# A change to a kernel

A Trainium2 kernel in raw Bass. Each change is traced through the code before it is run; then its result is given, and at the end why.

## The inputs

From the reference program:

~~~python
D_MODEL = 1024
BATCH = 1
SEQ = 128
DEPTH = 1
DEC_BATCH = 1
DEC_SEQ = 2048
PAST_LEN = 256
GRID_W = 64
CHUNK = 128
D_A = 1024
H_A = 4
DH_A = D_A // H_A
D_B = 1024
G_B = 4
DG_B = D_B // G_B
N_IF = 2 * 2 * H_A
N_IN = 5 * D_A + N_IF + 3 * D_B + 2 * D_MODEL
EPS = 1e-6
kernel_name = "hybrid_mlstm_gmlp_diffusion_step"
_drawn_inputs = setup_inputs
def setup_inputs(seed: int = 0) -> dict:
    key = jax.random.key(seed)
    ks = jax.random.split(key, 20)
    nrm = lambda k, shape, s: jax.random.normal(k, shape, jnp.float32) * s
    f_bias = jnp.linspace(3.0, 6.0, H_A, dtype=jnp.float32)
    b_if = jnp.stack([nrm(ks[9], (DEPTH, 2, H_A), 0.1),
                      f_bias + nrm(ks[10], (DEPTH, 2, H_A), 0.1)], axis=2)
    return {
        "x_prompt": nrm(ks[0], (BATCH, SEQ, D_MODEL), 1.0),
        "x_sample": nrm(ks[1], (DEC_BATCH, DEC_SEQ, D_MODEL), 1.0),
        "c": nrm(ks[2], (DEC_BATCH, D_MODEL), 1.0),
        "state_C": nrm(ks[3], (DEC_BATCH, DEPTH, 2, H_A, DH_A, DH_A), 0.5),
        "state_n": nrm(ks[4], (DEC_BATCH, DEPTH, 2, H_A, DH_A), 0.5),
        "state_m": nrm(ks[5], (DEC_BATCH, DEPTH, 2, H_A), 1.0),
        "c_ctx": nrm(ks[6], (D_MODEL,), 1.0),
        "norm_g": 1.0 + nrm(ks[7], (DEPTH, D_MODEL), 0.02),
        "w_ada": nrm(ks[8], (DEPTH, D_MODEL, 3 * D_MODEL), 0.5 * D_MODEL ** -0.5),
        "b_ada": nrm(ks[11], (DEPTH, 3 * D_MODEL), 0.02),
        "w_in": nrm(ks[12], (DEPTH, D_MODEL, N_IN), D_MODEL ** -0.5),
        "b_if": b_if,
        "g_sgu": 1.0 + nrm(ks[13], (DEPTH, D_B), 0.02),
        "w_s": nrm(ks[14], (DEPTH, G_B, CHUNK, CHUNK), CHUNK ** -0.5),
        "b_s": 1.0 + nrm(ks[15], (DEPTH, G_B, CHUNK), 0.1),
        "w_proj_a": nrm(ks[16], (DEPTH, D_A, D_MODEL), D_A ** -0.5),
        "w_proj_b": nrm(ks[17], (DEPTH, D_B, D_MODEL), D_B ** -0.5),
        "w_out": nrm(ks[18], (DEPTH, D_MODEL, D_MODEL), D_MODEL ** -0.5),
        "norm_f": 1.0 + nrm(ks[19], (D_MODEL,), 0.02),
    }
def setup_inputs(seed=0):
    import zlib
    import numpy as np
    out = dict(_drawn_inputs(seed))
    spreads = {}
    factors = {'state_C': 8.0,
     'state_n': 4.378,
     'state_m': 6.591,
     'g_sgu': 8.0,
     'b_s': 4.942,
     'norm_f': 2.84}
    for name, (base, spread) in spreads.items():
        noise = np.random.default_rng([zlib.crc32(name.encode()), seed]).standard_normal(out[name].shape)
        drawn = base * np.exp(spread * noise) if base else spread * noise
        out[name] = __import__('jax').numpy.asarray(drawn.astype(out[name].dtype))
    for name, factor in factors.items():
        out[name] = (out[name] * factor).astype(out[name].dtype)
    return out
~~~

## The kernel

This version passes the check below. Parts that the changes do not touch are left out, as marked.

~~~python
from contextlib import ExitStack
import concourse.bass as bass
from concourse import mybir
F32 = mybir.dt.float32
F32R = mybir.dt.float32r
ALU = mybir.AluOpType
ACT = mybir.ActivationFunctionType
P = 128
D = 1024
KT = D // P
H = 4
DH = D // H
HT = DH // P
N_IF = 2 * 2 * H
CTX = 1
LAT = 16
NC = CTX + LAT
TOK = NC * P
EPS = 1e-6
MASKED = -1.0e30
BLOCKS = [(b * 512, min(512, TOK - b * 512)) for b in range((TOK + 511) // 512)]
NB = len(BLOCKS)
DE = DH + 1
Q0, K0, V0, O0, Z0 = (i * D for i in range(5))
IF0 = 5 * D
U0, VB0, ZB0, GA0, GB0 = (IF0 + N_IF + i * D for i in range(5))
def wait(eng, sem, value):
    if not (isinstance(value, int) and value <= 0):
        eng.wait_ge(sem, value)
passed = []
def wait_alone(eng, sem, value):
    if not isinstance(value, int):
        eng.wait_ge(sem, value)
        eng.sem_inc(passed[-1], 1)
    elif value > 0:
        eng.wait_ge(sem, value)
def build(nc, x_prompt, x_sample, c, state_C, state_n, state_m, c_ctx, norm_g, w_ada, b_ada, w_in, b_if,
# ... lines 38 to 41 left out
    def sem(name, software_dma=False):
        if software_dma:
            return top.enter_context(nc.semaphore(name))
        made = nc.semaphore(name)
        held.append((made, made.__enter__()))
        return held[-1][1]
    def stage_end():
        with nc.Block() as block:
            @block.gpsimd
            def _(pool):
                for _, s in held:
                    pool.sem_clear(s)
        while held:
            held.pop()[0].__exit__(None, None, None)
    def sb(stack, name, shape, dt=F32):
        return stack.enter_context(nc.sbuf_tensor(name, shape, dt))
    def ps(stack, name, shape):
        return stack.enter_context(nc.psum_tensor(name, shape, F32))
    def dram(name, shape):
        return nc.dram_tensor(name, shape, F32, kind="Internal").ap()
# ... lines 62 to 73 left out
    with top:
        passed.append(top.enter_context(nc.semaphore("passed")))
# ... lines 76 to 79 left out
        with ExitStack() as st:
# ... lines 81 to 96 left out
            GRP = 4
# ... lines 98 to 133 left out
                def _(act):
                    act.wait_ge(c_loaded, 64)
                    nc.scalar.activation(csig[:, :, :], cT[:, :, :], ACT.Sigmoid).then_inc(sig_done, 1)
                @block.tensor
                def _(pe):
                    pe.wait_ge(silu_done, 1)
                    for g in range(6):
                        s = g % 2
                        pe.wait_ge(wada_loaded[s], 16 * (g // 2 + 1))
                        for n in range(GRP):
                            for k in range(KT):
                                last = nc.tensor.matmul(psmod[:, g * GRP + n, :], wada[:, s, k, n * P:(n + 1) * P],
                                                        csil[:, k, :], start=(k == 0), stop=(k == KT - 1))
                        last.then_inc(mod_mm[s], 1)
                @block.vector
                def _(dve):
                    dve.wait_ge(sig_done, 1)
                    nc.vector.tensor_tensor(csil[:, :, :], cT[:, :, :], csig[:, :, :], ALU.mult).then_inc(silu_done, 1)
                    dve.wait_ge(mod_mm[1], 3)
                    nc.vector.tensor_tensor(modT[:, :, :], psmod[:, :, :],
                                            badaT[:, :].unsqueeze(2).broadcast_to([P, 3 * KT, 2]),
                                            ALU.add).then_inc(mod_biased, 1)
                    dve.wait_ge(mod_biased, 1)
                    for j in range(2):
                        nc.vector.scalar_tensor_tensor(out=modA[:, :, j], in0=modT[:, KT:2 * KT, j], scalar=1.0,
                                                       in1=gT[:, :], op0=ALU.add, op1=ALU.mult
                                                       ).then_inc(mod_ready, 1)
# ... lines 161 to 190 left out
def norm_phase(nc, sem, sb, ps, x_prompt, x_sample, ident, modT, modA, hsp):
# ... lines 192 to 202 left out
    with ExitStack() as st:
# ... lines 204 to 208 left out
        def chunks(eng, step):
            step(0, 0, None, 0, 0)
            with eng.Fori(0, LAT // 2) as i:
                step(1, i, 2 * i, 1, (2 * i + CTX) * P)
                step(0, i + 1, 2 * i + 1, 1, (2 * i + 1 + CTX) * P)
        with nc.Block() as block:
            @block.sync
            def _(sp):
                def step(s, n, c, stream, t0):
                    wait_alone(sp, turned[s], n)
                    src = x_prompt[0] if c is None else x_sample[0][bass.ds(c * P, P), :]
                    sp.dma_start(xt[:, s, :], src).then_inc(x_loaded[s], 16)
                chunks(sp, step)
            @block.gpsimd
            def _(pool):
                def step(s, n, c, stream, t0):
                    pool.wait_ge(var_done[s], n + 1)
                    nc.gpsimd.tensor_tensor(ss[:, s, 2:3], ss[:, s, 1:2], ss[:, s, 3:4], ALU.pow).then_inc(rstd_done[s], 1)
                nc.gpsimd.memset(ss[:, :, 3:4], -0.5).then_inc(half_made, 1)
                pool.wait_ge(half_made, 1)
                chunks(pool, step)
            @block.scalar
            def _(act):
                def step(s, n, c, stream, t0):
                    act.wait_ge(x_loaded[s], (n + 1) * 16)
                    nc.scalar.activation(sq[:, :], xt[:, s, :], ACT.Square, accum_out=ss[:, s, 0:1]).then_inc(sq_done[s], 1)
                    act.wait_ge(mod_add[s], n + 1)
                    nc.scalar.activation(hsp[:, 0, :, bass.ds(t0, P)], hx[:, s, :, :], ACT.Copy).then_inc(hi_done[s], 1)
                chunks(act, step)
            @block.vector
            def _(dve):
                def step(s, n, c, stream, t0):
# ... lines 241 to 244 left out
                    dve.wait_ge(turned[s], n + 1)
                    wait(dve, lo_done[s], n)
                    nc.vector.tensor_tensor(hx[:, s, :, :], pt[s][:, :, :],
                                            modA[:, :, stream:stream + 1].broadcast_to([P, KT, P]), ALU.mult).then_inc(mod_mul[s], 1)
# ... lines 249 to 256 left out
            def _(pe):
                def step(s, n, c, stream, t0):
                    pe.wait_ge(scaled[s], n + 1)
                    wait(pe, mod_mul[s], n)
                    for k in range(KT):
                        last = nc.tensor.transpose(pt[s][:, k, :], xt[:, s, k * P:(k + 1) * P], ident[:, :])
                    last.then_inc(turned[s], 1)
                chunks(pe, step)
NP = 4
SETS = 2
class Phase:
    def __init__(self, kind, w, cols, outs, gain=None, add=False):
        self.kind, self.w, self.cols, self.outs, self.gain, self.add = kind, w, cols, outs, gain, add
        self.iters = {"if": 1, "nat": H, "mg": KT // (2 * SETS)}.get(kind, KT // SETS)
        blocks = (NC + 1) // 2 if kind == "nat" else NB
        self.last = blocks - 1
        self.steps = [(e, b) for e in ((1,) if kind == "if" else (0, 1)) for b in range(blocks)]
        self.n_ready = 1 if kind in ("if", "oz", "uz") else 2
        self.n_sig = {"oz": 2, "uz": 1, "mg": 32}.get(kind, 0)
        self.n_part = {"oz": 1, "uz": 1}.get(kind, 0)
        self.n_stored = 16 if kind in ("if", "oz", "uz", "nat") else 32
    def columns(self, e, i):
        if self.kind == "if":
            at = [IF0, IF0 + P]
        elif self.kind == "nat":
            at = [self.cols[e] + DH * i, self.cols[e] + DH * i + P]
        elif self.kind == "mg":
            at = [(4 * i + 2 * e) * P, (4 * i + 2 * e + 1) * P]
        else:
            at = [c0 + (2 * i + e) * P for c0 in self.cols]
        return [self.w[:, bass.ds(a, P)] for a in at]
class Count:
    def __init__(self, base, per):
        self.base, self.per = base, per
    def at(self, i, more=0):
        return self.base + more + (self.per * i if self.per else 0)
class Step:
    def __init__(self, e, b, p, done, ready, sig, part, stored):
        self.e, self.b, self.p = e, b, p
        self.done, self.ready, self.sig, self.part, self.stored = done, ready, sig, part, stored
# ... lines 297 to 302 left out
        def adds(n, b):
            return {"done": 0 if b == ph.last else 1, "ready": ph.n_ready, "sig": ph.n_sig,
                    "part": ph.n_part, "stored": ph.n_stored}[n]
# ... lines 306 to 320 left out
def streamed_products(nc, sem, sb, ps, tag, res, phases):
# ... lines 322 to 332 left out
    with ExitStack() as st:
# ... lines 334 to 337 left out
        def walk(eng, body):
            for ph, steps, used in planned:
                if ph.iters == 1:
                    for s in steps:
                        body(ph, s, 0, used)
                else:
                    with eng.Fori(0, ph.iters) as i:
                        for s in steps:
                            body(ph, s, i, used)
        def wait_products(eng, ph, s, i, used):
            if s.b == ph.last:
                eng.wait_ge(w_used[s.e], used[s.e] + i + 1)
            else:
                eng.wait_ge(blk_done[s.p], s.done.at(i, 1))
        def look_ahead(ph, s, i, used, split):
            if s.b != 1:
                return
            if ph.kind == "if":
                split(0, used[0], 1)
            elif s.e == 0:
                split(1, used[1] + i, used[0] + used[1] + 2 * i + 1)
            else:
                split(0, used[0] + i + 1, used[0] + used[1] + 2 * i + 2)
        with nc.Block() as block:
            @block.sync
            def _(sp):
                def load(n, columns):
                    wait_alone(sp, w_all_lo, n)
                    for h, src in enumerate(columns):
                        sp.dma_start(raw[:, :, h * P:(h + 1) * P],
                                     src.rearrange("(k p) n -> p k n", p=P)).then_inc(raw_loaded, 16)
# ... lines 369 to 384 left out
            def _(act):
                def split(e, n, n_all):
                    act.wait_ge(raw_loaded, 32 * (n_all + 1))
                    wait(act, w_used[e], n)
                    nc.scalar.activation(wsp[:, e, 0, :, :], raw[:, :, :], ACT.Copy).then_inc(w_hi, 1)
                def body(ph, s, i, used):
# ... lines 391 to 394 left out
                    if kind == "mg":
                        wait(act, stored[r], s.stored.at(i))
                        t0, width = BLOCKS[s.b]
                        for h in range(2):
# ... lines 399 to 402 left out
                    wait_products(act, ph, s, i, used)
                    wait(act, stored[r], s.stored.at(i))
                    width = DH if kind == "nat" else BLOCKS[s.b][1]
                    A, B = (bank[r][h][:, 0:width] for h in range(2))
# ... lines 407 to 423 left out
            def _(dve):
                def split(e, n, n_all):
                    dve.wait_ge(w_hi, n_all + 1)
                    nc.vector.tensor_tensor(wsp[:, e, 1, :, :], raw[:, :, :],
                                            wsp[:, e, 0, :, :].bitcast(F32), ALU.subtract).then_inc(w_all_lo, 1)
                def body(ph, s, i, used):
# ... lines 430 to 432 left out
                    A, B = (bank[r][h][:, 0:width] for h in range(2))
                    s0, s1 = (stage[:, r, h, 0:width] for h in range(2))
                    if kind == "if":
                        wait_products(dve, ph, s, i, used)
                        wait(dve, stored[r], s.stored.at(i))
                        nc.vector.tensor_copy(stage[0:N_IF, r, 0, 0:width], bank[r][0][0:N_IF, 0:width]
                                              ).then_inc(ready[r], 1)
                    elif kind == "qk" or kind == "nat":
                        if kind == "nat" and s.b == ph.last:
                            return
                        wait_products(dve, ph, s, i, used)
                        wait(dve, stored[r], s.stored.at(i))
                        nc.vector.tensor_copy(s1, B).then_inc(ready[r], 1)
                    elif kind == "oz":
# ... lines 447 to 463 left out
            def _(pe):
                def body(ph, s, i, used):
                    if s.b == 0:
                        loads = (0 if ph.kind == "if" else used[0] + used[1] + 2 * i + s.e)
                        pe.wait_ge(w_all_lo, loads + 1)
                    wait(pe, ready[s.p], s.ready.at(i))
                    for h in range(1 if ph.kind == "if" else 2):
                        if ph.kind == "nat" and 2 * s.b + h >= NC:
# ... lines 472 to 537 left out
        def ch(x):
            return x.rearrange("h (c t) -> h c t", t=P)
        with nc.Block() as block:
            @block.gpsimd
            def _(pool):
                nc.gpsimd.memset(keep[:, :, :, :], 1.0).then_inc(const_rows, 1)
                pool.wait_ge(const_rows, 1)
                nc.gpsimd.memset(keep[:, 0, :, 0:1], 0.0).then_inc(const_rows, 1)
                nc.gpsimd.memset(keep[:, 1, :, P - 1:P], 0.0).then_inc(const_rows, 1)
# ... lines 547 to 570 left out
            def _(pe):
                pe.wait_ge(back, 32)
                for c in range(NC):
                    if c >= 2:
                        pe.wait_ge(taken, c - 1)
                    nc.tensor.transpose(pt[c % 2][:, :], rows[:, c * P:(c + 1) * P],
                                        ident[0:6 * H, 0:6 * H]).then_inc(turned, 1)
            def step_list(d):
                pass
            @block.scalar
            def _(act):
                for d in range(2):
                    n0 = n_steps * d
                    act.wait_ge(chain, n0 + 3)
                    nc.scalar.activation(t1[:, :], t1[:, :], ACT.Exp, scale=-1.0).then_inc(chain, 1)
                    act.wait_ge(chain, n0 + 4)
                    nc.scalar.activation(t1[:, :], t1[:, :], ACT.Ln, bias=1.0).then_inc(chain, 1)
                    act.wait_ge(chain, n0 + 12)
                    nc.scalar.activation(outs[d][1][:, :], outs[d][1][:, :], ACT.Exp).then_inc(chain, 1)
                    act.wait_ge(chain, n0 + 13)
                    nc.scalar.activation(outs[d][2][:, :], m[:, :], ACT.Exp, scale=-1.0).then_inc(chain, 1)
# ... lines 592 to 598 left out
                    def rev(x):
                        return x[:, ::-1] if d else x
# ... lines 601 to 636 left out
def sgu_phase(nc, sem, sb, ps, vb_d, u_d, w_s, b_s, g_sgu, ident, ysp):
    def two(name):
        return [sem(f"s_{name}{s}") for s in range(2)]
# ... lines 640 to 644 left out
    with ExitStack() as st:
# ... lines 646 to 656 left out
        def chunks(eng, step):
            step(0, 0, 0)
            with eng.Fori(0, (NC - 1) // 2) as i:
                step(1, i, 2 * i + 1)
                step(0, i + 1, 2 * i + 2)
        with nc.Block() as block:
# ... lines 663 to 669 left out
                def step(s, n, c):
                    wait_alone(sp, mixed[s], n)
                    sp.dma_start(vt[:, s, :], vb_d[bass.ds(c * P, P), :]).then_inc(v_loaded[s], 16)
                    wait_alone(sp, gated[s], n)
                    sp.dma_start(ut[:, s, :, :], u_d[:, :, bass.ds(c * P, P)].rearrange("k p t -> p k t")
                                 ).then_inc(u_loaded[s], 16)
                chunks(sp, step)
            @block.gpsimd
            def _(pool):
                def step(s, n, c):
                    wait_alone(pool, var_done[s], n + 1)
                    nc.gpsimd.tensor_tensor(ss[:, s, 2:3], ss[:, s, 1:2], ss[:, s, 3:4], ALU.pow).then_inc(rstd_done[s], 1)
                nc.gpsimd.memset(ss[:, :, 3:4], -0.5).then_inc(half_made, 1)
                pool.wait_ge(half_made, 1)
                chunks(pool, step)
            @block.scalar
            def _(act):
                def step(s, n, c):
                    act.wait_ge(v_loaded[s], 16 * n + 16)
                    nc.scalar.activation(sq[:, :], vt[:, s, :], ACT.Square, accum_out=ss[:, s, 0:1]).then_inc(sq_done[s], 1)
                    act.wait_ge(rstd_done[s], n + 1)
                    nc.scalar.activation(vt[:, s, :], vt[:, s, :], ACT.Copy, scale=ss[:, s, 2:3]).then_inc(v_scaled[s], 1)
                    act.wait_ge(gated[s], n + 1)
                    nc.scalar.activation(ysp[:, 0, :, bass.ds(c * P, P)], yt[:, s, :, :], ACT.Copy).then_inc(hi_done[s], 1)
                chunks(act, step)
            @block.tensor
            def _(pe):
# ... lines 697 to 701 left out
                def step(s, n, c):
                    pe.wait_ge(v_scaled[s], n + 1)
                    wait(pe, mix_read[s], n)
                    for k in range(KT):
                        last = nc.tensor.matmul(pm[s][:, k, :], vt[:, s, k * P:(k + 1) * P], wsT[:, k // HT, :],
                                                start=True, stop=True)
                    last.then_inc(mixed[s], 1)
                chunks(pe, step)
            @block.vector
            def _(dve):
                dve.wait_ge(w_turned, 1)
                nc.vector.tensor_copy(wsT[:, :, :], pw[:, :, :]).then_inc(w_taken, 1)
                def step(s, n, c):
                    dve.wait_ge(sq_done[s], n + 1)
                    nc.vector.tensor_scalar(ss[:, s, 1:2], ss[:, s, 0:1], 1.0 / D, EPS, ALU.mult, ALU.add).then_inc(var_done[s], 1)
                    dve.wait_ge(mixed[s], n + 1)
                    wait(dve, lo_done[s], n)
                    for k in range(KT):
                        last = nc.vector.scalar_tensor_tensor(out=yt[:, s, k, :], in0=pm[s][:, k, :], scalar=gcol[:, k:k + 1],
# ... lines 721 to 729 left out
def mlstm_phase(nc, sem, sb, ps, qk_d, v_d, gate_d, r_d, state_C, state_n, new_C, new_n,
                ident, mask, cols, spb, ysp):
    def per(name, n=2):
        return [sem(f"m_{name}{d}") for d in range(n)]
    SL = 3
# ... lines 735 to 740 left out
    (sk_done, masked, e_done, p_done, ke_done, inter_done, inter_read, intra_done, x_done, neg_done, den_done,
     rec_done, c_updated, h_done, hi_done) = (per(n) for n in (
         "sk_done", "masked", "e_done", "p_done", "ke_done", "inter_done", "inter_read", "intra_done",
         "x_done", "neg_done", "den_done", "rec_done", "c_updated", "h_done", "hi_done"))
    hT_done, gated = sem("m_hT_done"), sem("m_gated")
    ctx_c_taken, ctx_stored = sem("m_ctx_c_taken"), sem("m_ctx_stored", software_dma=True)
    HALF = LAT // 2
    with ExitStack() as st:
# ... lines 749 to 755 left out
        xt = sb(st, "m_xt", [P, 2, DE])
        hs = sb(st, "m_hs", [P, 2, DH])
        dn = sb(st, "m_dn", [P, 2, 2])
        hst = sb(st, "m_hst", [P, NC, DH])
        cc = hst[:, HALF:HALF + 3, :].rearrange("p a n -> p (a n)")[:, 0:HT * DE].rearrange("p (a n) -> p a n", a=HT)
        C = sb(st, "m_C", [P, 2 * H, HT, DE])
        psk = [ps(st, f"m_psk{d}", [P, 3, P]) for d in range(2)]
        pnu = [ps(st, f"m_pnu{d}", [P, DE]) for d in range(2)]
        pin = ps(st, "m_pin", [P, DE])
        phT = ps(st, "m_phT", [P, 2, HT, P])
        pc = ps(st, "m_pc", [P, 2, 512])
        raw = hst[:, 0:2 * HT, :].rearrange("p (j a) k -> p j a k", a=HT)
        with nc.Block() as block:
            @block.sync
            def _(sp):
                with nc.allow_non_contiguous_dma("normalisers"):
                    for j in range(2 * H):
                        d, h = j // H, j % H
                        sp.dma_start(C[:, j, :, DH], state_n[0, 0, d, h].rearrange("(a p) -> p a", p=P)
                                     ).then_inc(n_loaded, 16)
                for j in range(2 * H):
                    if j >= 2:
                        sp.wait_ge(st_turned, j - 1)
                    sp.dma_start(raw[:, j % 2, :, :], state_C[0, 0, j // H, j % H].rearrange("(a p) k -> p a k", p=P)
                                 ).then_inc(raw_loaded[j % 2], 16)
                sp.wait_ge(n_loaded, 2 * H * 16)
            @block.gpsimd
            def _(pool):
                nc.gpsimd.memset(vt[:, :, :, DH:DE], 1.0).then_inc(ones_made, 1)
                pool.wait_ge(ones_made, 1)
            @block.tensor
            def _(pe):
                for j in range(2 * H):
                    pe.wait_ge(raw_loaded[j % 2], 16 * (j // 2 + 1))
                    if j >= 2:
                        pe.wait_ge(st_taken, j - 1)
                    for a in range(HT):
                        for b in range(HT):
                            last = nc.tensor.transpose(pc[:, j % 2, b * DH + a * P:b * DH + (a + 1) * P],
                                                       raw[:, j % 2, a, b * P:(b + 1) * P], ident[:, :])
                    last.then_inc(st_turned, 1)
            @block.vector
            def _(dve):
                for j in range(2 * H):
                    dve.wait_ge(st_turned, j + 1)
                    nc.vector.tensor_copy(C[:, j, :, 0:DH], pc[:, j % 2, :].rearrange("p (b v) -> p b v", b=HT)
                                          ).then_inc(st_taken, 1)
        class Step:
            def __init__(self, h, j=None, slot=2, pair=0, join=False, first=True):
                self.h, self.ctx, self.join, self.s = h, j is None, join, slot
                self.slot_keys = h * (LAT + 1) + (0 if first else j)
                self.slot_inter = h * LAT + (0 if first else j - 1)
                if j is None:
                    self.uses, self.n, self.l, self.c = h, h * (LAT + 1), h * LAT, (0, 0)
                    self.f, self.t = (h * HALF, h * (HALF + 1)), h * (HALF + 1)
                    self.finish, self.gs, self.g = (1,), 1, (h * (HALF // 2), h * (HALF // 2 + 1))
                else:
                    self.uses, self.n, self.l = h * HALF + pair, h * (LAT + 1) + 1 + j, h * LAT + j
                    self.c = (j + CTX, NC - 1 - j)
                    self.f, self.t = (h * HALF + j - HALF, h * (HALF + 1) + 1 + j - HALF), h * (HALF + 1) + 1 + j - HALF
                    self.finish = (0, 1) if join else ()
                    self.gs, nth = slot, pair - HALF // 2
                    self.g = (h * (HALF // 2) + nth, h * (HALF // 2 + slot) + nth + slot)
        def latent(h, at, i=0):
            return Step(h, 2 * i + at, at % 2, i + at // 2, at >= HALF, at < 2)
        def walk(eng, turn):
            with eng.Fori(0, H) as h:
                ctx = Step(h)
                turn(None, ctx, None)
                turn(ctx, latent(h, 0), None)
                turn(latent(h, 0), latent(h, 1), ctx)
                with eng.Fori(0, (HALF - 2) // 2) as i:
                    for j in (1, 2):
                        turn(latent(h, j, i), latent(h, j + 1, i), None)
                turn(latent(h, HALF - 1), latent(h, HALF), None)
                turn(latent(h, HALF), latent(h, HALF + 1), None)
                with eng.Fori(0, (HALF - 2) // 2) as i:
                    for j in (HALF + 1, HALF + 2):
                        turn(latent(h, j, i), latent(h, j + 1, i), latent(h, j - 1, i))
                turn(latent(h, LAT - 1), None, latent(h, LAT - 2))
                turn(None, None, latent(h, LAT - 1))
        def flat(x):
            return x.rearrange("p a n -> p (a n)")
        with nc.Block() as block:
            @block.sync
            def _(sp):
                def turn(cur, w, prev):
                    if w is None:
                        return
                    s, h = w.s, w.h
                    for d in range(2):
                        wait_alone(sp, ke_done[d], w.slot_keys)
                        sp.dma_start(rt[:, d, s, :], r_d[bass.ds(H * d + h, 1), bass.ds(w.c[d] * P, P)].broadcast_to([P, P])
                                     ).then_inc(r_loaded[d][s], 16)
                    for d in range(2):
                        wait_alone(sp, inter_done[d], w.slot_inter)
                        sp.dma_start(qkt[:, d, s, :, :, :].rearrange("p a r t -> p (a r) t"),
                                     qk_d[bass.ds(HT * h, HT), :, :, bass.ds(w.c[d] * P, P)].rearrange("a r p t -> p (a r) t")).then_inc(qk_loaded[d][s], 16)
                    for d in range(2):
                        wait_alone(sp, c_done[d][s], w.uses)
                        sp.dma_start(vt[:, d, s, 0:DH], v_d[bass.ds(w.c[d] * P, P), bass.ds(h * DH, DH)]
                                     ).then_inc(v_loaded[d][s], 16)
                walk(sp, turn)
            def col(w, d, q):
                return cols[:, bass.ds(w.c[d], 1), bass.ds((2 * q + d) * H + w.h, 1)].rearrange("p a b -> p (a b)")
            def out_tile(w, d, part):
                return ysp[:, part, bass.ds(HT * w.h, HT), bass.ds(w.c[d] * P, P)]
            @block.tensor
            def _(pe):
                def scores(w, d):
                    s = w.s
                    pe.wait_ge(qk_loaded[d][s], 16 * w.uses + 16)
                    wait(pe, ke_done[d], w.n)
                    for a in range(HT):
                        nc.tensor.matmul(psk[d][:, 0, :], qkt[:, d, s, a, 1, :], qkt[:, d, s, a, 0, :], start=(a == 0), stop=(a == HT - 1))
                    for a in range(HT):
                        last = nc.tensor.transpose(psk[d][:, 1 + a, :], qkt[:, d, s, a, 1, :], ident[:, :])
                    last.then_inc(sk_done[d], 1)
                def from_state(w, d):
                    wait(pe, c_updated[d], w.l)
                    wait(pe, inter_read[1 - d], w.l + d)
                    for a in range(HT):
                        last = nc.tensor.matmul(pin[:, :], qkt[:, d, w.s, a, 0, :],
                                                flat(C[:, bass.ds(H * d + w.h, 1), a, :]),
                                                start=(a == 0), stop=(a == HT - 1))
                    last.then_inc(inter_done[d], 1)
                def within(w, d):
                    pe.wait_ge(v_loaded[d][w.s], 16 * w.uses + 16)
                    pe.wait_ge(p_done[d], w.n + 1)
                    wait(pe, x_done[d], w.n)
                    nc.tensor.matmul(pnu[d][:, :], pr[:, d, :], vt[:, d, w.s, :], start=True, stop=True).then_inc(intra_done[d], 1)
                def own_state(w, d):
                    s = w.s
                    pe.wait_ge(ke_done[d], w.n + 1)
                    if w.ctx and d == 0:
                        wait(pe, c_updated[1], w.l)
                    elif w.ctx:
                        pe.wait_ge(ctx_c_taken, 2 * w.h + 1)
                    elif d == 0:
                        pe.wait_ge(ctx_c_taken, 2 * w.h + 2)
                        wait(pe, c_updated[1], w.l)
                    else:
                        pe.wait_ge(c_updated[0], w.l + 1)
                    for a in range(HT):
                        if w.ctx:
                            nc.tensor.matmul(pc[:, a, 0:DH], vt[:, d, s, a * P:(a + 1) * P], ke[:, d, :], start=True, stop=True)
                            last = nc.tensor.matmul(pc[:, a, DH:DE], ke[:, d, a * P:(a + 1) * P], vt[:, d, s, DH:DE],
                                                    start=True, stop=True)
                        else:
                            last = nc.tensor.matmul(pc[:, a, 0:DE], ke[:, d, a * P:(a + 1) * P], vt[:, d, s, :],
                                                    start=True, stop=True)
                    last.then_inc(c_done[d][s], 1)
                def turn(cur, nxt, prev):
                    for d in range(2):
                        if cur and not cur.ctx:
                            from_state(cur, d)
                        if cur:
                            within(cur, d)
                    if cur:
                        own_state(cur, 0)
                    if prev and prev.finish:
                        for d in prev.finish:
                            pe.wait_ge(h_done[d], prev.n + 1)
                        wait(pe, gated, prev.t)
                        for d in prev.finish:
                            for a in range(HT):
                                last = nc.tensor.transpose(phT[:, d, a, :], hs[:, d, a * P:(a + 1) * P], ident[:, :])
                        last.then_inc(hT_done, 1)
                    if nxt:
                        scores(nxt, 0)
                    if cur:
                        own_state(cur, 1)
                    if nxt:
                        scores(nxt, 1)
                walk(pe, turn)
            @block.vector
            def _(dve):
                def exponents(w, d):
                    s = w.s
                    wait_alone(dve, r_loaded[d][s], 16 * w.uses + 16)
                    nc.vector.scalar_tensor_tensor(out=rt[:, d, s, :], in0=rt[:, d, s, :], scalar=col(w, d, 0), in1=mask[:, d, :],
                                                   op0=ALU.add, op1=ALU.add).then_inc(masked[d], 1)
                def probs(w, d):
                    dve.wait_ge(sk_done[d], w.n + 1)
                    dve.wait_ge(e_done[d], w.n + 1)
                    wait(dve, intra_done[d], w.n)
                    nc.vector.tensor_tensor(pr[:, d, :], psk[d][:, 0, :], rt[:, d, w.s, :], ALU.mult).then_inc(p_done[d], 1)
                def update(w, d):
                    dve.wait_ge(c_done[d][w.s], w.uses + 1)
                    if w.ctx:
                        if d == 0:
                            wait(dve, ctx_stored, 64 * w.h)
                        else:
                            dve.wait_ge(ctx_stored, 64 * w.h + 32)
                        nc.vector.tensor_copy(cc[:, :, :], pc[:, :, 0:DE]).then_inc(ctx_c_taken, 1)
                    else:
                        Cs = C[:, bass.ds(H * d + w.h, 1), :, :].rearrange("p a b n -> p (a b) n")
                        nc.vector.scalar_tensor_tensor(out=Cs, in0=Cs,
                                                       scalar=flat(spb[:, bass.ds(H * d + w.h, 1), bass.ds(w.c[d], 1)]),
                                                       in1=pc[:, :, 0:DE], op0=ALU.mult, op1=ALU.add).then_inc(c_updated[d], 1)
                def num(w, d):
                    dve.wait_ge(intra_done[d], w.n + 1)
                    if w.ctx:
                        nc.vector.tensor_copy(xt[:, d, :], pnu[d][:, :]).then_inc(x_done[d], 1)
                    else:
                        dve.wait_ge(inter_read[d], w.l + 1)
                        nc.vector.tensor_tensor(xt[:, d, :], pnu[d][:, :], it[:, d, :], ALU.add).then_inc(x_done[d], 1)
                def den(w):
                    for d in range(2):
                        wait_alone(dve, x_done[d], w.n + 1)
                        nc.vector.scalar_tensor_tensor(out=dn[:, d, 1:2], in0=xt[:, d, DH:DE], scalar=-1.0, in1=col(w, d, 2),
                                                       op0=ALU.mult, op1=ALU.max).then_inc(neg_done[d], 1)
                    for d in range(2):
                        dve.wait_ge(neg_done[d], w.n + 1)
                        nc.vector.tensor_tensor(dn[:, d, 0:1], dn[:, d, 1:2], xt[:, d, DH:DE], ALU.max).then_inc(den_done[d], 1)
                    for d in range(2):
                        dve.wait_ge(den_done[d], w.n + 1)
                        nc.vector.reciprocal(dn[:, d, 1:2], dn[:, d, 0:1]).then_inc(rec_done[d], 1)
                def out(w, d):
                    dve.wait_ge(rec_done[d], w.n + 1)
                    mine = flat(hst[:, bass.ds(w.c[d], 1), :])
                    if d in w.finish:
                        if w.ctx:
                            dve.wait_ge(h_done[0], w.n + 1)
                        else:
                            dve.wait_ge(h_done[1 - d], w.h * (LAT + 1) + 1 + HALF)
                        wait(dve, hT_done, w.t)
                        nc.vector.scalar_tensor_tensor(out=hs[:, d, :], in0=xt[:, d, 0:DH], scalar=dn[:, d, 1:2], in1=mine,
                                                       op0=ALU.mult, op1=ALU.add).then_inc(h_done[d], 1)
                    else:
                        nc.vector.tensor_scalar(mine, xt[:, d, 0:DH], dn[:, d, 1:2], None, ALU.mult).then_inc(h_done[d], 1)
                def gate(w):
                    dve.wait_ge(hT_done, w.t + 1)
                    for d in w.finish:
                        dve.wait_ge(g_loaded[d][w.gs], 16 * w.g[d] + 16)
                    ds = slice(w.finish[0], 2)
                    nc.vector.tensor_tensor(gt[:, w.gs, ds, :, :], phT[:, ds, :, :], gt[:, w.gs, ds, :, :], ALU.mult
                                            ).then_inc(gated, 1)
                def turn(cur, nxt, prev):
                    if nxt:
                        exponents(nxt, 0)
                        exponents(nxt, 1)
                    if cur:
                        num(cur, 0)
                        num(cur, 1)
                        update(cur, 0)
                        den(cur)
                        out(cur, 0)
                        out(cur, 1)
                    if prev and prev.finish:
                        gate(prev)
                    if nxt:
                        probs(nxt, 0)
                    if cur:
                        update(cur, 1)
                    if nxt:
                        probs(nxt, 1)
                    if prev and prev.ctx:
                        wait_alone(dve, ctx_stored, 64 * prev.h + 64)
                walk(dve, turn)
            @block.scalar
            def _(act):
                def weights(w, d):
                    act.wait_ge(masked[d], w.n + 1)
                    nc.scalar.activation(rt[:, d, w.s, :], rt[:, d, w.s, :], ACT.Exp).then_inc(e_done[d], 1)
                def inter(w, d):
                    act.wait_ge(inter_done[d], w.l + 1)
                    wait(act, x_done[d], w.n)
                    nc.scalar.activation(it[:, d, :], pin[:, :], ACT.Copy, scale=col(w, d, 1)).then_inc(inter_read[d], 1)
                def keys(w, d):
                    act.wait_ge(p_done[d], w.n + 1)
                    if w.ctx:
                        wait(act, c_done[d][1], w.h * HALF)
                    elif w.s == 0:
                        wait(act, c_done[d][1], w.uses)
                        act.wait_ge(c_done[d][2], w.h + 1)
                    else:
                        act.wait_ge(c_done[d][0], w.uses + 1)
                    end = 0 if d else P - 1
                    nc.scalar.activation(ke[:, d, :], psk[d][:, 1:3, :].rearrange("p a t -> p (a t)"), ACT.Copy,
                                         scale=rt[:, d, w.s, end:end + 1]).then_inc(ke_done[d], 1)
                def turn(cur, nxt, prev):
                    if nxt:
                        weights(nxt, 0)
                        weights(nxt, 1)
                    if cur and not cur.ctx:
                        inter(cur, 0)
                        inter(cur, 1)
                    for d in prev.finish if prev else ():
                        act.wait_ge(gated, prev.t + 1)
                        nc.scalar.activation(out_tile(prev, d, 0), gt[:, prev.gs, d, :, :], ACT.Copy).then_inc(hi_done[d], 1)
                    if nxt:
                        keys(nxt, 0)
                        keys(nxt, 1)
                walk(act, turn)
            @block.gpsimd
            def _(pool):
                def turn(cur, nxt, prev):
                    if cur and cur.ctx:
                        for d in range(2):
                            wait_alone(pool, ctx_c_taken, 2 * cur.h + d + 1)
                            pool.dma_start(new_C[0, 0, d][bass.ds(cur.h, 1)].rearrange("a (v p) k -> p (a v) k", p=P),
                                           cc[:, :, 0:DH]).then_inc(ctx_stored, 16)
                            with nc.allow_non_contiguous_dma("normalisers"):
                                pool.dma_start(new_n[0, 0, d][bass.ds(cur.h, 1)].rearrange("a (v p) -> p (a v)", p=P),
                                               cc[:, :, DH]).then_inc(ctx_stored, 16)
                    for d in prev.finish if prev else ():
                        wait_alone(pool, hi_done[d], prev.f[d] + 1)
                        nc.gpsimd.tensor_tensor(out_tile(prev, d, 1), gt[:, prev.gs, d, :, :], out_tile(prev, d, 0).bitcast(F32),
                                                ALU.subtract).then_inc(lo_done[d][prev.gs], 1)
                    for d in nxt.finish if nxt else ():
                        wait_alone(pool, lo_done[d][nxt.gs], nxt.g[d])
                        pool.dma_start(gt[:, nxt.gs, d, :, :], gate_d[bass.ds(HT * nxt.h, HT), :, bass.ds(nxt.c[d] * P, P)]
                                       .rearrange("a p t -> p a t")).then_inc(g_loaded[d][nxt.gs], 16)
                walk(pool, turn)
                pool.wait_ge(ctx_stored, 64 * H)
def out_phase(nc, sem, sb, ps, m_d, w_out, gate_d, x_prompt, x_sample, norm_f, y_prompt, y_sample):
    def two(name):
        return [sem(f"o_{name}{s}") for s in range(2)]
    half_made = sem("o_half_made")
    w_loaded, w_hi, w_lo, const_loaded = two("w_loaded"), sem("o_w_hi"), sem("o_w_lo"), sem("o_const")
    m_loaded, x_loaded, m_hi, m_lo, prod, gated, added, sq_done, var_done, rstd_done, out_done = (
        two(n) for n in ("m_loaded", "x_loaded", "m_hi", "m_lo", "prod", "gated", "added", "sq_done",
                         "var_done", "rstd_done", "out_done"))
    stored = [sem(f"o_stored{s}", software_dma=True) for s in range(2)]
    with ExitStack() as st:
        raw = sb(st, "o_raw", [P, 2, D])
        wsp = sb(st, "o_wsp", [P, 2, KT, D], F32R)
        mt = sb(st, "o_mt", [P, 2, KT, P])
        msp = sb(st, "o_msp", [P, 2, 2, KT, P], F32R)
        xt = sb(st, "o_xt", [P, 2, D])
        yt = sb(st, "o_yt", [P, 2, D])
        ot = sb(st, "o_ot", [P, 2, D])
        sq = sb(st, "o_sq", [P, D])
        ss = sb(st, "o_ss", [P, 2, 4])
        gb = sb(st, "o_gb", [P, 2, D])
        nf = sb(st, "o_nf", [P, D])
        pp = [ps(st, f"o_pp{s}", [P, 2, 512]) for s in range(2)]
        def chunks(eng, step):
            step(0, 0, 0, 0, None)
            with eng.Fori(0, LAT // 2) as i:
                step(1, i, 2 * i + 1, 1, 2 * i)
                step(0, i + 1, 2 * i + 2, 1, 2 * i + 1)
        with nc.Block() as block:
            @block.sync
            def _(sp):
                for k in range(KT):
                    if k >= 2:
                        sp.wait_ge(w_lo, k - 1)
                    sp.dma_start(raw[:, k % 2, :], w_out[k * P:(k + 1) * P, :]).then_inc(w_loaded[k % 2], 16)
                sp.dma_start(gb[:, :, :], gate_d.rearrange("(a j) n -> a j n", a=1).broadcast_to([P, 2, D])).then_inc(const_loaded, 16)
                sp.dma_start(nf[:, :], norm_f.rearrange("(a n) -> a n", a=1).broadcast_to([P, D])).then_inc(const_loaded, 16)
                def step(s, n, c, j, lat):
                    wait_alone(sp, m_lo[s], n)
                    sp.dma_start(mt[:, s, :, :], m_d[:, :, bass.ds(c * P, P)].rearrange("k p t -> p k t")).then_inc(m_loaded[s], 16)
                    wait_alone(sp, added[s], n)
                    sp.dma_start(xt[:, s, :], x_prompt[0] if lat is None else x_sample[0][bass.ds(lat * P, P), :]
                                 ).then_inc(x_loaded[s], 16)
                chunks(sp, step)
            @block.gpsimd
            def _(pool):
                def step(s, n, c, j, lat):
                    wait_alone(pool, var_done[s], n + 1)
                    nc.gpsimd.tensor_tensor(ss[:, s, 2:3], ss[:, s, 1:2], ss[:, s, 3:4], ALU.pow).then_inc(rstd_done[s], 1)
                    wait_alone(pool, out_done[s], n + 1)
                    pool.dma_start(y_prompt[0] if lat is None else y_sample[0][bass.ds(lat * P, P), :], ot[:, s, :]
                                   ).then_inc(stored[s], 16)
                nc.gpsimd.memset(ss[:, :, 3:4], -0.5).then_inc(half_made, 1)
                pool.wait_ge(half_made, 1)
                chunks(pool, step)
                pool.wait_ge(stored[0], 16 * (LAT // 2 + 1))
                pool.wait_ge(stored[1], 16 * (LAT // 2))
            @block.scalar
            def _(act):
                for k in range(KT):
                    act.wait_ge(w_loaded[k % 2], 16 * (k // 2 + 1))
                    nc.scalar.activation(wsp[:, 0, k, :], raw[:, k % 2, :], ACT.Copy).then_inc(w_hi, 1)
                def step(s, n, c, j, lat):
                    act.wait_ge(m_loaded[s], 16 * n + 16)
                    wait(act, prod[s], n)
                    nc.scalar.activation(msp[:, s, 0, :, :], mt[:, s, :, :], ACT.Copy).then_inc(m_hi[s], 1)
                def late(s, n):
                    act.wait_ge(added[s], n + 1)
                    nc.scalar.activation(sq[:, :], yt[:, s, :], ACT.Square, accum_out=ss[:, s, 0:1]).then_inc(sq_done[s], 1)
                step(0, 0, 0, 0, None)
                with act.Fori(0, LAT // 2) as i:
                    step(1, i, 2 * i + 1, 1, 2 * i)
                    late(0, i)
                    step(0, i + 1, 2 * i + 2, 1, 2 * i + 1)
                    late(1, i)
                late(0, LAT // 2)
            @block.tensor
            def _(pe):
                pe.wait_ge(w_lo, KT)
                def step(s, n, c, j, lat):
                    pe.wait_ge(m_lo[s], n + 1)
                    wait(pe, gated[s], n)
                    for half in range(2):
                        for k in range(KT):
                            for q, (mp, wp) in enumerate(((1, 0), (0, 1), (0, 0))):
                                last = nc.tensor.matmul(pp[s][:, half, :], msp[:, s, mp, k, :],
                                                        wsp[:, wp, k, half * 512:(half + 1) * 512],
                                                        start=(k == 0 and q == 0), stop=(k == KT - 1 and q == 2))
                    last.then_inc(prod[s], 1)
                chunks(pe, step)
            @block.vector
            def _(dve):
                for k in range(KT):
                    dve.wait_ge(w_hi, k + 1)
                    nc.vector.tensor_tensor(wsp[:, 1, k, :], raw[:, k % 2, :], wsp[:, 0, k, :].bitcast(F32),
                                            ALU.subtract).then_inc(w_lo, 1)
                dve.wait_ge(const_loaded, 32)
                def step(s, n, c, j, lat):
                    dve.wait_ge(m_hi[s], n + 1)
                    nc.vector.tensor_tensor(msp[:, s, 1, :, :], mt[:, s, :, :], msp[:, s, 0, :, :].bitcast(F32),
                                            ALU.subtract).then_inc(m_lo[s], 1)
                def late(s, n, j):
                    dve.wait_ge(prod[s], n + 1)
                    wait(dve, out_done[s], n)
                    nc.vector.tensor_tensor(yt[:, s, :], pp[s][:, :, :].rearrange("p a n -> p (a n)"), gb[:, j, :],
                                            ALU.mult).then_inc(gated[s], 1)
                    dve.wait_ge(gated[s], n + 1)
                    dve.wait_ge(x_loaded[s], 16 * n + 16)
                    nc.vector.tensor_tensor(yt[:, s, :], yt[:, s, :], xt[:, s, :], ALU.add).then_inc(added[s], 1)
                    dve.wait_ge(sq_done[s], n + 1)
                    nc.vector.tensor_scalar(ss[:, s, 1:2], ss[:, s, 0:1], 1.0 / D, EPS, ALU.mult, ALU.add).then_inc(var_done[s], 1)
                    dve.wait_ge(rstd_done[s], n + 1)
                    wait(dve, stored[s], 16 * n)
                    nc.vector.scalar_tensor_tensor(out=ot[:, s, :], in0=yt[:, s, :], scalar=ss[:, s, 2:3], in1=nf[:, :],
                                                   op0=ALU.mult, op1=ALU.mult).then_inc(out_done[s], 1)
                step(0, 0, 0, 0, None)
                step(1, 0, 1, 1, 0)
                late(0, 0, 0)
                with dve.Fori(0, LAT // 2 - 1) as i:
                    step(0, i + 1, 2 * i + 2, 1, 2 * i + 1)
                    late(1, i, 1)
                    step(1, i + 1, 2 * i + 3, 1, 2 * i + 2)
                    late(0, i + 1, 1)
                step(0, LAT // 2, LAT, 1, LAT - 1)
                late(1, LAT // 2 - 1, 1)
                late(0, LAT // 2, 1)
_INS = ["x_prompt", "x_sample", "c", "state_C", "state_n", "state_m", "c_ctx", "norm_g", "w_ada", "b_ada", "w_in",
        "b_if", "g_sgu", "w_s", "b_s", "w_proj_a", "w_proj_b", "w_out", "norm_f"]
_OUTS = [(1, 128, 1024), (1, 2048, 1024), (1, 1, 2, 4, 256, 256), (1, 1, 2, 4, 256), (1, 1, 2, 4)]
def kernel(**inputs):
    import numpy as _np
    import concourse.bacc as _bacc
    from concourse.bass_utils import run_bass_kernel_spmd as _run
    nc = _bacc.Bacc("TRN2", target_bir_lowering=False, num_devices=1)
    arrays, args = {}, []
    for name in _INS:
        a = _np.ascontiguousarray(inputs[name])
        arrays[f"in_{name}"] = a
        args.append(nc.dram_tensor(f"in_{name}", a.shape, mybir.dt.from_np(a.dtype), kind="ExternalInput").ap())
    for i, shape in enumerate(_OUTS):
        args.append(nc.dram_tensor(f"out_{i}", shape, F32, kind="ExternalOutput").ap())
    build(nc, *args)
    r = _run(nc, [arrays], core_ids=[0])
    return tuple(r.results[0][f"out_{i}"] for i in range(len(_OUTS)))
~~~

## The check

Each version is built for the chip and then run in the instruction-level simulator with its race detector on. The run must end, and the outputs must be finite and agree with the reference within bounds. A version can fail by a data race, a semaphore race, a deadlock, NaN or inf, wrong values, a read of memory that it has not written, or a refusal by the build. The simulator fills memory that was never written with NaN and refuses most reads of bytes that still belong to an earlier tile.

## Change 1, to the kernel above

~~~diff
--- before.py
+++ after.py
@@ -955,6 +955,7 @@
                                                        in1=pc[:, :, 0:DE], op0=ALU.mult, op1=ALU.add).then_inc(c_updated[d], 1)
                 def num(w, d):
                     dve.wait_ge(intra_done[d], w.n + 1)
+                    wait(dve, h_done[d], w.n)
                     if w.ctx:
                         nc.vector.tensor_copy(xt[:, d, :], pnu[d][:, :]).then_inc(x_done[d], 1)
                     else:
@@ -1000,16 +1001,17 @@
                         num(cur, 1)
                         update(cur, 0)
                         den(cur)
-                        out(cur, 0)
-                        out(cur, 1)
+                    if nxt:
+                        probs(nxt, 0)
                     if prev and prev.finish:
                         gate(prev)
-                    if nxt:
-                        probs(nxt, 0)
                     if cur:
                         update(cur, 1)
                     if nxt:
                         probs(nxt, 1)
+                    if cur:
+                        out(cur, 0)
+                        out(cur, 1)
                     if prev and prev.ctx:
                         wait_alone(dve, ctx_stored, 64 * prev.h + 64)
                 walk(dve, turn)
~~~

### Trace

1. Hunk one adds `wait(dve, h_done[d], w.n)` in `num`, touching semaphore h_done[0/1] ahead of the write of xt[:, d, :]. Hunk two moves `probs(nxt, 0)` (psk[0], rt, pr[0], p_done[0]) ahead of `gate(prev)`. It also moves `out(cur, 0)` and `out(cur, 1)` (xt, dn, hst, hs, h_done) behind `probs(nxt, 1)`. No shape or allocation changes.

2. Is w.n the right count? Each `out` increments h_done[d] once, in either branch. A head has one context turn and 16 latent turns, 17 in all. Context of head 0: n = 0, already met. Latent j=0: n = 1, met by the context `out`. Latent 8: n = 9. Context of head 1: n = 17, met by latent 15 of head 0. Every target equals the number of `out` calls earlier in DVE program order, so the wait never asks for a later one.

3. Can xt or dn be overwritten before the delayed `out` reads it? Between `den(cur)` and `out(cur, d)` stand probs, gate and update, which write pr, gt, cc or C. The next writer of xt[d] is the next turn's `num`, now behind h_done. `den` writes dn after `wait_alone(dve, x_done[d], w.n + 1)`, which follows that num. RAW on dn is held by `dve.wait_ge(rec_done[d], w.n + 1)`. This closes.

4. Could `probs(nxt, 0)` wait on something now behind it? It needs sk_done[0], e_done[0] and intra_done[0] >= nxt.n. The PE turn order is: per direction from_state(cur) (latent turns) and within(cur), then own_state(cur,0), the prev transposes, scores(nxt,0), own_state(cur,1), scores(nxt,1). The transposes ask `pe.wait_ge(h_done[d], prev.n + 1)`, given at the end of the preceding DVE turn, and `gated` >= prev.t, earlier gates only. own_state(cur,0) needs ke_done of cur and earlier updates. The ACT's weights(nxt) precede its inter and gated waits. No cycle appears.

5. Does anything in the current turn need h_done of cur before `probs(nxt, 1)`? scores(nxt,1) follows own_state(cur,1), which needs ke_done[1] for cur and c_updated[0] >= l+1, or ctx_c_taken >= 2h+1. `update(cur, 0)` still comes before the moved calls. scores also needs ke_done[1] >= nxt.n, from the previous ACT turn. Only the next PE turn asks for h_done of cur.

6. ACT: `act.wait_ge(gated, prev.t + 1)` comes before keys(nxt). The gate needs hT_done, available once the PE transposes, and the g load. The gate sits after probs(nxt,0), which does not depend on keys(nxt). update(cur,1) needs own_state(cur,1), which uses the old keys. Closed.

7. hs: for j=8 in head 0, t = 1; `wait(dve, hT_done, w.t)` needs the context's transpose. For j=9, t = 2: the transposes of j=8 occur in this PE turn before scores(9's successor,0), hence before the delayed `out`. phT is rewritten only after `wait(pe, gated, prev.t)`. The last, j=15 with t = 8, is gated in `turn(None, None, latent(h, LAT - 1))`; its h_done was posted one turn before.

8. Does hst still hold the right halves at the join? j=8 has c=(9,8), and waits h_done[1-d] >= 17h+9, given after j=7's `out`, which ended the preceding turn. Chunk 9 was written by direction 1 at j=7, chunk 8 by direction 0. At the context, `dve.wait_ge(h_done[0], w.n + 1)` follows out(cur,0), so hst[0] is ready.

9. cc covers hst chunks 8 to 10. In the context turn update(cur,1) now precedes `out`, but out writes only chunk 0. Latent 0 writes chunks 1 and 16, then `wait_alone(dve, ctx_stored, 64 * prev.h + 64)` ends that turn. The first write into the alias is j=6, chunk 10. In the next head cc is written after num's new wait has covered all earlier reads of hst. The Pool stores rely only on ctx_c_taken and so do not wait on the moved `out`.

10. PSUM: psk[0], psk[1], pnu[0], pnu[1], pin and phT each take a bank and pc two, eight in all. psk is rewritten after ke_done, which follows the probs read through p_done. pr is guarded by `wait(dve, intra_done[d], w.n)`. The gate's phT read is ordered both ways. No bank conflict opens.

11. Is the new wait legal? It is a DVE wait on an expression already used as w.n + 1. Three waits in a row already occur in `out`. h_done has a single incrementing engine and no clear inside the phase.

12. The moves follow existing semaphore edges. The riskiest access is the next turn's write of xt against the delayed read in `out`, closed by `wait(dve, h_done[d], w.n)`. The forecast is a pass, with small residual doubt over builder details.

Verdict before the run: it passes the check (chance of passing: 93 in 100).

### Result

The version passed the check.

## Why change 1 passed

A near version failed with a data race:

~~~text
RaceCondition: Single-core race (core 0)
WRITE(m_xt) without proper synchronization with prior op READ(m_xt) which is DVE instruction #954, but this WRITE is only synchronized with DVE instructions through #953.
Prior Instruction I-9065 : DVE TensorScalarPtr out=[dt.float32@m_hs_set:[[512, 128], [1, 256]]] in=[dt.float32@m_xt_set:[[514, 128], [1, 256]], dt.float32@m_dn_set+1:[[4, 128], [1, 1]], dt.float32@m_hst_set:R[DVE_tmp_9070][[4352, 128], [1, 256]]] op0=AluOpType.mult reverse0=False op1=AluOpType.add reverse1=False apply_transpose=False is_tensor_scalar_addr=False is_scalar_tensor_tensor=True is_tensor_tensor_scan=False negate_second_output=False  update:S[m_h_done0]++1
[cut]
~~~

From that version to this one:

~~~diff
--- before.py
+++ after.py
@@ -956,4 +956,5 @@
                 def num(w, d):
                     dve.wait_ge(intra_done[d], w.n + 1)
+                    wait(dve, h_done[d], w.n)
                     if w.ctx:
                         nc.vector.tensor_copy(xt[:, d, :], pnu[d][:, :]).then_inc(x_done[d], 1)
~~~

The delayed `out` reads `xt`, and the next turn's `num` rewrites it. In the original order `out` came before `probs(nxt, d)`. `num` waits on `intra_done[d]`, which `within` posts only after `p_done[d]`, so that wait covered `out` through in-order DVE completion. With `out` behind `probs(nxt, 1)`, the chain stops short of it.

The near version differs only by lacking `wait(dve, h_done[d], w.n)`. Its message says the `m_xt` write is synchronized through #953, while the reader is #954, which writes `m_hs` and increments `m_h_done0`. That is a finishing `out` of direction 0.

The writer is not named. It is likely `num` of the last latent step. There `nxt` is None, so no new `weights` precede `inter`, and ACT's last tie to the DVE is `p_done[1]`. In middle latent turns `masked` through `weights` and `inter_read` appears to cover `out`.

The added wait asks for the preceding step's `out` in the same direction, already issued, so it closes the race without deadlock. The deciding rule comes from the message: DVE program order alone does not order this overwrite. The Trainium skill's VectorE page measures a same-engine read-after-write hazard, not this write-after-read.

The trace in hindsight. The forecast was right. Step 3 decided it, naming the next `num` as the overwriter of `xt` and the new wait as its guard; step 2 showed that the count is reachable: 1 at latent 0, 9 at latent 8, 17 at the next head's context.

Step 5 is false in "Only the next PE turn asks for h_done of cur": the next DVE `num` also asks for it through `w.n`, and the context's `out(cur, 1)` asks for `h_done[0]` at `w.n + 1` in the same turn. Neither blocks, because the posting `out` is earlier in DVE order.

The trace did not say that `intra_done` formerly covered `out`. The pass settles, for the simulator, step 12's doubt over builder details. Chip behaviour is not run.

To carry over. When a DVE read is moved behind the instruction whose semaphore chain formerly covered it, check which wait the next overwriter of that buffer still has, including the last loop turn where the look-ahead work is absent.
